# A change to a kernel

A Trainium2 kernel in Tile. Each change is traced through the code before it is run; then its result is given, and at the end why.

## The inputs

From the reference program:

~~~python
D_MODEL = 1024
BATCH = 1
SEQ = 256
DEPTH = 4
CHUNK = 64
N_MIXERS = 3
HEAD_DIM = 64
N_HEADS = D_MODEL // HEAD_DIM
D_FF = -(-8 * D_MODEL // (3 * 256)) * 256
RMS_EPS = 1e-6
ROPE_THETA = 10000.0
RW_DECAY_LORA = max(32, int(round(1.8 * D_MODEL ** 0.5 / 32)) * 32)
RW_AAA_LORA = max(32, int(round(1.8 * D_MODEL ** 0.5 / 32)) * 32)
RW_MV_LORA = max(32, int(round(1.3 * D_MODEL ** 0.5 / 32)) * 32)
RW_GATE_LORA = max(32, int(round(0.6 * D_MODEL ** 0.8 / 32)) * 32)
RW_GN_EPS = HEAD_DIM * 1e-5
SB_QBLOCK = 128
DS_TOPK_MAX = 256
DS_IDX_HEADS = 8
DS_IDX_DIM = 64
DS_QBLOCK = CHUNK
DS_IN_WIDTH = 3 * D_MODEL + DS_IDX_HEADS * DS_IDX_DIM + DS_IDX_DIM + DS_IDX_HEADS
N_RWKV = (DEPTH + 2) // 3
N_SB = (DEPTH + 1) // 3
N_DSA = DEPTH // 3
kernel_name = 'hybrid_rwkv7_stickbreak_dsa'
~~~

The reference program's inputs, by name, type and shape:

~~~text
x: float32 [1, 256, 1024]
norm_mix: float32 [4, 1024]
norm_ffn: float32 [4, 1024]
ffn_w_gu: float32 [4, 1024, 5632]
ffn_w_down: float32 [4, 2816, 1024]
rw_mix: float32 [2, 6, 1024]
rw_w_rkv: float32 [2, 3, 1024, 1024]
rw_w0: float32 [2, 1024]
rw_w1: float32 [2, 1024, 64]
rw_w2: float32 [2, 64, 1024]
rw_a0: float32 [2, 1024]
rw_a1: float32 [2, 1024, 64]
rw_a2: float32 [2, 64, 1024]
rw_g1: float32 [2, 1024, 160]
rw_g2: float32 [2, 160, 1024]
rw_v0: float32 [1, 1024]
rw_v1: float32 [1, 1024, 32]
rw_v2: float32 [1, 32, 1024]
rw_k_k: float32 [2, 1024]
rw_k_a: float32 [2, 1024]
rw_r_k: float32 [2, 16, 64]
rw_ln_w: float32 [2, 1024]
rw_ln_b: float32 [2, 1024]
rw_w_out: float32 [2, 1024, 1024]
sb_w_qkv: float32 [1, 1024, 3072]
sb_w_out: float32 [1, 1024, 1024]
ds_w_in: float32 [1, 1024, 3656]
ds_q_norm: float32 [1, 64]
ds_k_norm: float32 [1, 64]
ds_w_out: float32 [1, 1024, 1024]
~~~

## The kernel

This version passes the check below. Parts that the changes do not touch are left out, as marked.

~~~python
import collections
import heapq
import math
import random
from contextlib import ExitStack
import numpy as np
import concourse.bass as bass
import concourse.tile as tile
from concourse import mybir
from concourse._compat import with_exitstack
F32 = mybir.dt.float32
F32R = mybir.dt.float32r
BF16 = mybir.dt.bfloat16
AF = mybir.ActivationFunctionType
ALU = mybir.AluOpType
AX = mybir.AxisListType
PSUM = bass.MemoryType.PSUM
DRAM = bass.MemoryType.DRAM
P = 128
S = 256
D = 1024
NC = D // P
NF = 11
C = 64
NCH = S // C
HD = 64
NIDX = 8
NSEL = 64
GRAN = 2048
PIECE = 1024
RAWS = 3
TS = 8
XMS = 4
NEG = -1.0e30
TINY_SS = 1e-24
DECAY = -math.exp(-0.5)
VECS = (
# ... lines 38 to 42 left out
VIDX = {n: i for i, n in enumerate(VECS)}
CONSTS = [("ident", 128), ("bones", 128), ("center", 128), ("twice", 128), ("mstrict", 64), ("mincl", 64),
          ("ntri", 128), ("nones", 128), ("msb", 128),
          ("rot", 128), ("dupi", 128), ("dupr", 128), ("cos", 256), ("sin", 256)]
COFF = {}
_o = 0
for _n, _w in CONSTS:
    COFF[_n] = (_o, _w)
    _o += _w
NCONST = _o
CSPLIT = [0, COFF["ntri"][0], COFF["rot"][0], NCONST]
class Region:
    def __init__(self, p0, p1, cols, width):
        self.p0, self.p1 = p0, p1
        cols = np.asarray(cols).ravel()
        self.lo, self.hi = int(cols.min()), int(cols.max()) + 1
        self.mask = None
        if len(cols) < self.hi - self.lo or len(np.unique(cols)) < self.hi - self.lo:
            self.mask = np.zeros(width, bool)
            self.mask[cols] = True
    def meets(self, o):
        if self.p0 >= o.p1 or o.p0 >= self.p1 or self.lo >= o.hi or o.lo >= self.hi:
            return False
        if self.mask is None and o.mask is None:
            return True
        lo, hi = max(self.lo, o.lo), min(self.hi, o.hi)
        a = True if self.mask is None else self.mask[lo:hi]
        b = True if o.mask is None else o.mask[lo:hi]
        return bool(np.any(a & b))
    def covers(self, o):
        return self.mask is None and self.p0 <= o.p0 and self.p1 >= o.p1 and self.lo <= o.lo and self.hi >= o.hi
class Buf:
    def __init__(self, pool, shape, dtype, group, name, kind):
        self.pool, self.shape, self.dtype, self.group, self.name, self.kind = pool, list(shape), dtype, group, name, kind
        self.width = int(np.prod(shape[1:]))
        self.writes, self.reads, self.ops, self.roots = [], [], [], []
        self.real = self.slot = None
    def view(self):
        return View(self, (), 0, self.shape[0], np.arange(self.width).reshape(self.shape[1:]), self.dtype)
    def get(self):
        if self.real is None:
            kw = {} if self.slot is None else {"tag": self.slot, "bufs": 1}
            self.real = self.pool.tile(self.shape, self.dtype, name=self.name, **kw)
        return self.real
class View:
    def __init__(self, buf, steps, p0, p1, cols, dtype):
        self.buf, self.steps, self.p0, self.p1, self.cols, self.dtype = buf, steps, p0, p1, cols, dtype
    def _with(self, step, p0=None, p1=None, cols=None, dtype=None):
        return View(self.buf, self.steps + (step,), self.p0 if p0 is None else p0, self.p1 if p1 is None else p1,
                    self.cols if cols is None else cols, dtype or self.dtype)
    def __getitem__(self, idx):
        if not isinstance(idx, tuple):
            idx = (idx,)
        step = ("get", idx)
        if self.buf.kind == "dram":
            return self._with(step)
        a, b, _ = idx[0].indices(self.p1 - self.p0)
        return self._with(step, self.p0 + a, self.p0 + b, self.cols[idx[1:]])
    def rearrange(self, pattern, **sizes):
        step = ("rearrange", pattern, sizes)
        if self.buf.kind == "dram":
            return self._with(step)
        def parse(text):
            side, group = [], None
            for tok in text.replace("(", " ( ").replace(")", " ) ").split():
                if tok == "(":
                    group = []
                elif tok == ")":
                    side, group = side + [group], None
                elif group is not None:
                    group.append(tok)
                else:
                    side.append([tok])
            return side
        left, right = map(parse, pattern.split("->"))
        dims = []
        for g, n in zip(left[1:], self.cols.shape):
            known = int(np.prod([sizes.get(t, 1) for t in g]))
            dims += [(t, sizes.get(t, n // known if len(g) > 1 else n)) for t in g]
        names = [t for t, _ in dims]
        c = self.cols.reshape([n for _, n in dims])
        c = c.transpose([names.index(t) for g in right[1:] for t in g])
        size = dict(dims)
        return self._with(step, cols=c.reshape([int(np.prod([size[t] for t in g])) for g in right[1:]]))
    def to_broadcast(self, shape):
        return self._with(("to_broadcast", list(shape)), cols=np.broadcast_to(self.cols, shape[1:]))
    def bitcast(self, dtype):
        return self._with(("bitcast", dtype), dtype=dtype)
    def real(self):
        ap = self.buf.get()
        for step, *args in self.steps:
            if step == "get":
                ap = ap[args[0]]
            elif step == "rearrange":
                ap = ap.rearrange(args[0], **args[1])
            else:
                ap = getattr(ap, step)(*args)
        return ap
    def region(self):
        if self.buf.kind != "sbuf":
            return Region(0, 1, [0], 1)
        return Region(self.p0, self.p1, self.cols, self.buf.width)
    @property
    def size(self):
        return int(self.cols.size) if self.buf.kind != "dram" else 0
class Op:
    def __init__(self, eng):
        self.eng, self.instrs, self.cost, self.table, self.cols = eng, [], 0.0, None, 0.0
        self.preds, self.succs, self.alts, self.warmer, self.parts, self.lead = set(), [], {}, False, False, None
        self.end, self.bufs, self.ns, self.lag = 0.0, [], 0.0, 0.0
class Queue:
    def __init__(self, plan, name):
        self.plan, self.name = plan, name
    def __getattr__(self, method):
        return lambda *args, **kw: self.plan.record(self.name, method, args, kw)
TABLES = {AF.Ln: "natural_log_exp_and_others", AF.Exp: "natural_log_exp_and_others", AF.Sigmoid: "sigmoid_and_others",
          AF.Tanh: "sigmoid_and_others", AF.Silu: "silu_and_others"}
ALTS = {("any", "copy"): [("scalar", "copy"), ("vector", "tensor_copy")],
        ("any", "tensor_tensor"): [("vector", "tensor_tensor")],
        ("any", "memset"): [("gpsimd", "memset"), ("vector", "memset")]}
FORMS = {
# ... lines 164 to 171 left out
WINDOW, BUSY = 3413.0, 3300.0
WARMERS = 2
ROW = 3
GAP = 1100.0
RESERVES = (1, 2, 3, 4, 5, 6)
ROUNDS = 16
GAPS = (0.0, 1e3, 2e3, 5e3, 1e4, 3e4, 1e5)
SEEDS, SIGMA = (), 400.0
WAIT = {"tensor": 85.0, "vector": 55.0, "scalar": 40.0, "gpsimd": 40.0, "sync": 0.0}
SPLITS = ('K', 'K')
FREE = ("raw", "xm")
FIRST = ("xb_0", "wh_0", "wh_1", "wh_2", "wl_0", "wl_1", "wl_2", "QC_0", "SZ_0", "PR_0", "s0_0", "s1_0", "SA_0")
LINE = 128
LEAD = {"xb_0": 32, "wh_0": 0, "SZ_0": 32}
BIAS = {"vector": 2.0}
ALPHA, MARGIN = 4.0, 2000.0
SWITCH = 95.0
STICK = 1000.0
FULL, PART, TINY, TRANS = 218.0, 81.0, 30.0, 109.0
LATENCY = {"tensor": 200, "scalar": 130, "vector": 130, "gpsimd": 110, "sync": 2000}
# ... lines 192 to 224 left out
def _columns(method, out, ins):
    w, x = ins[:2]
    if method == "transpose":
        return x.size
    if w.dtype != F32:
        return x.size
    return 4 * x.size * (w.p1 - w.p0) / P * min(1.0, w.size / P) if w.size > 32 else 0.0
class Plan:
    def __init__(self):
        self.ops, self.bufs, self.unit_op, self.groups, self.stage = [], [], None, {}, 0
    def queue(self, name):
        return Queue(self, name)
    def tile(self, pool, shape, dtype, group, name, kind="sbuf"):
        b = Buf(pool, shape, dtype, group, name, kind)
        self.bufs.append(b)
        return b.view()
    def unit(self, at_once=1, ns=0.0):
        plan = self
        class Unit:
            def __enter__(self):
                plan.unit_op = Op("tensor")
                plan.unit_op.ns = ns
            def __exit__(self, *_):
                op, plan.unit_op = plan.unit_op, None
                op.cost /= at_once
                op.cost = op.ns or op.cost
                plan._add(op)
        return Unit()
    def _add(self, op):
        op.preds.discard(op)
        op.idx, op.stage = len(self.ops), self.stage
        self.ops.append(op)
# ... lines 257 to 311 left out
    def after(self, op, preds):
        op.preds |= set(preds)
    def in_turn(self, since, *names):
        ops = [o for o in self.ops[since:] if o.eng == "tensor" and o.instrs[0][1][0].buf.name.startswith(names)]
        for o in ops[1:]:
            o.lead = ops[0]
    def _lead(self):
        for o in self.ops:
            if o.lead is not None:
                o.rank = o.lead.rank - 1e-3 * (o.idx - o.lead.idx)
# ... lines 322 to 333 left out
        load, table, now, before = None, None, [], []
# ... lines 335 to 350 left out
        at = {o: i for i, o in enumerate(order)}
# ... lines 352 to 377 left out
    def _fits(self, order):
        at = {o: i for i, o in enumerate(order)}
        for g, bufs in self.placed.items():
            last = [(-1.0, -1.0)] * self.counts.get(g, 1)
            for b in sorted(bufs, key=lambda b: min(at[o] for o in b.ops)):
                k = min(range(len(last)), key=lambda i: last[i][0])
                if last[k][1] > min(at[o] for o in b.ops):
                    return False
                last[k] = max(o.end for o in b.ops), max(at[o] for o in b.ops)
        return True
# ... lines 388 to 391 left out
        slots = {g: {k: 0.0 for k in range(counts[g])} for g in self.grouped}
# ... lines 393 to 398 left out
        def push(o):
            for e in o.alts or (o.eng,):
                heapq.heappush(pending[e], (o.at, o.idx, o))
# ... lines 402 to 418 left out
        def take(want):
            for b, k in want:
                del slots[b.group][k]
                b.slot = f"{b.group}_{k}"
        def release(o):
            for b in o.bufs:
                b.left -= 1
                b.free_at = max(b.free_at, o.end + LATENCY[o.eng])
                if not b.left:
                    slots[b.group][int(b.slot.rsplit("_", 1)[1])] = b.free_at
                    wake(b.group, b.free_at)
        def wake(g, at):
            again, blocked[g] = blocked[g], []
            for w in again:
                if w.start is None:
                    w.at = max(w.at, at)
                    push(w)
        def filled(t):
            while recent and recent[0][0] <= t - 2 * WINDOW:
                recent.popleft()
            return sum(c * max(0.0, min(1.0, (e - t + WINDOW) / d)) for e, d, c in recent)
        def keep_warm(t):
            nonlocal parts
            w = Op("tensor")
            t, parts = t + (SWITCH if parts else 0.0), False
            w.start, w.idx, w.warmer = t, -1, True
            w.cost = WARMERS * 109.0 * (2 if filled(t) < 0.8 * BUSY else 1)
            out.append(w)
            recent.append((t + w.cost, w.cost, WARMERS * 256.0))
            free["tensor"] = t + w.cost
        def elsewhere(o, e, t, rank):
            here = t + o.alts[e][1] * BIAS.get(e, 1.0)
            for x in o.alts:
                if x != e:
                    busy = sum(q.cost for r, _, q in ready[x] if q.start is None and q is not o and r < rank)
                    if max(free[x], t) + busy + o.alts[x][1] * BIAS.get(x, 1.0) + (60 if x == "gpsimd" else 0) < here:
                        return True
            return False
        def sooner(o, e, t):
            c = o.alts[e][1] if o.alts else o.cost
            for at, _, q in pending[e]:
                if at < t + c and q.start is None and q.rank > o.rank + MARGIN and t + c - at > ALPHA * (at - t):
                    return True
            return False
# ... lines 463 to 506 left out
        done, stalled, force, row = 0, {}, False, 0
# ... lines 508 to 581 left out
    def _run(self, counts, order, seeds=()):
        self._place(counts, order, seeds)
        for reserve in RESERVES:
            r = self._schedule(counts, reserve)
            if r is not None:
                break
        first = self._first() + [r[0]]
        return r, [b - a for a, b in zip(first, first[1:])]
    def _first(self):
        return [0.0] + [min(o.start for o in self.ops if o.stage == k and o.eng == "tensor") for k in range(1, self.stage + 1)]
# ... lines 592 to 636 left out
    def _lat(o, s):
        if o.eng == s.eng:
            return 0.0 if not o.instrs or o.eng in ("tensor", "sync") else 140.0 if o.eng == "scalar" else 125.0
        if o.eng == "sync":
            return 2000.0 + o.lag
        return LATENCY[o.eng]
    def emit(self, nc, counts, warmer):
        def real(a):
            return a.real() if isinstance(a, View) else a
        ops = self.schedule(counts)
        at = 0
        for tag in FIRST:
            b = next(b for b in sorted((b for b in self.bufs if b.slot == tag and b.ops), key=lambda b: min(o.start for o in b.ops)))
            pad = (LEAD.get(tag, at % LINE) - at) % LINE
            if pad:
                b.pool.tile([P, pad // 4], F32, name=f"lead_{tag}")
# ... lines 653 to 663 left out
def trunk(ctx: ExitStack, tc: tile.TileContext, xT_in, vecs_in, wts, lora_in, consts_in, id32_in, outT, order, layers=None):
    nc = tc.nc
    ctx.enter_context(tc.manual_schedule())
    sb = ctx.enter_context(tc.tile_pool(name="sb", bufs=1))
    psum = ctx.enter_context(tc.tile_pool(name="psum", bufs=1, space=PSUM))
    dram = ctx.enter_context(tc.tile_pool(name="dram", bufs=1, space=DRAM))
    plan = Plan()
    pe, dve, act, pool, sp = (plan.queue(n) for n in ("tensor", "vector", "scalar", "gpsimd", "sync"))
    anye = plan.queue("any")
    unit = plan.unit
    def T(shape, group=None, name="t", dtype=F32):
        return plan.tile(sb, [P] + list(shape), dtype, group, name)
    def t1(name):
        return T([S], "t", name)
    def t2(name, dtype=F32):
        return T([2, S], "t2", name, dtype)
    def bank(name, group="ps"):
        return plan.tile(psum, [P, 512], F32, group, name, "psum")
# ... lines 682 to 686 left out
    one = T([P], "t", "one")
# ... lines 688 to 691 left out
    ct = {}
    def load_consts(k, place=None):
        ct[k] = T([CSPLIT[k + 1] - CSPLIT[k]], None, f"consts{k}") if place is None else place
        sp.dma_start(ct[k], consts_in[:, CSPLIT[k]:CSPLIT[k + 1]])
    def consts0():
        load_consts(0)
        pool.tensor_copy(identb, cst("ident"))
        anye.copy(bonesr, cst("bones"))
    def cst(name):
        o, w = COFF[name]
        k = max(i for i in range(3) if CSPLIT[i] <= o)
        return ct[k][:, o - CSPLIT[k]:o - CSPLIT[k] + w]
    def vec(name, c):
        return vt[:, VIDX[name], c:c + 1]
# ... lines 706 to 720 left out
    def f(ap):
        return ap.bitcast(F32)
    def piece(key, raw=None, parts=None):
        i = len(order)
        order.append(key)
        r = T([PIECE], "raw", f"raw{i}") if raw is None else raw
        sp.dma_start(r, wts[i])
        h, l = (T([PIECE], "wh", f"wh{i}", F32R), T([PIECE], "wl", f"wl{i}", F32R)) if parts is None else parts
        anye.copy(h, r)
        dve.tensor_tensor(l, r, f(h), op=ALU.subtract)
        return h, l
    def raw_piece(key):
        i = len(order)
        order.append(key)
        r = T([PIECE], "raw", f"raw{i}")
        sp.dma_start(r, wts[i])
        return r
    def mm3(out, w, x, start, stop):
        (wh, wl), (xh, xl) = w, x
        pe.matmul(out, wh, xh, start=start, stop=False)
        pe.matmul(out, wh, xl, start=False, stop=False)
        pe.matmul(out, wl, xh, start=False, stop=stop)
    def split(h, l, src):
        anye.copy(h, src)
        dve.tensor_tensor(l, src, f(h), op=ALU.subtract)
    def exact(out, w, x, hl):
        split(hl[0], hl[1], x)
        with unit():
            pe.matmul(out, w, hl[0], start=True, stop=False)
            pe.matmul(out, w, hl[1], start=False, stop=True)
    def v3(t, n):
        return t.rearrange("p (k m) -> p k m", k=n)
    def ab(t):
        return t.rearrange("p (a b) -> p a b", a=2)
    def flat(t):
        return t.rearrange("p a b -> p (a b)")
    def add2(t, o, eng=anye):
        eng.copy(t, o[:, S:])
        dve.tensor_tensor(t, o[:, :S], t, op=ALU.add)
    def gemm1(key, x, name, group="g", raw=None, parts=None):
        out = bank(name, group)
        wh, wl = [v3(t, NC) for t in piece(key, raw, parts)]
        for c in range(NC):
            with unit():
                pe.matmul(out, wh[:, c], flat(x[:, c]), start=(c == 0), stop=False)
                pe.matmul(out[:, :S], wl[:, c], x[:, c, 0], start=False, stop=(c == NC - 1))
        return out
    def gemm2(key, xs, name):
        out = bank(name, "g")
        for c in range(NC):
            if c % 4 == 0:
                wh, wl = [v3(t, 4) for t in piece(key + (c // 4,))]
            with unit():
                for i in range(2):
                    sl = slice(i * P, (i + 1) * P)
                    mm3(out[:, i * S:(i + 1) * S], (wh[:, c % 4, sl], wl[:, c % 4, sl]), xs(c),
                        start=(c == 0 and i == 0), stop=(c == NC - 1 and i == 1))
        return out
# ... lines 779 to 822 left out
    def rsqrt_of(ss, w, name, scale, bias):
        m, a, r = t1(name + "m")[:, :w], t1(name + "a")[:, :w], t1(name)[:, :w]
        act.activation(a, ss, AF.Ln, bias=bias, scale=scale)
        log = plan.ops[-1]
        dve.tensor_scalar(m, ss, scale, 1e-6, op0=ALU.mult, op1=ALU.add)
        plan.after(plan.ops[-1], [log])
        act.activation(r, a, AF.Exp, scale=-0.5)
        act.activation(a, r, AF.Square)
        dve.scalar_tensor_tensor(a, a, -0.5, m, op0=ALU.mult, op1=ALU.mult)
        dve.scalar_tensor_tensor(r, a, 1.5, r, op0=ALU.add, op1=ALU.mult)
        return r
    def rstd_bcast(summed=False):
        if summed:
            ss = nstate["ss"]
        else:
            ss, sq = bank("ss"), t1("ssq")
            anye.tensor_tensor(sq, nstate["acc"][:, 0], nstate["acc"][:, 1], op=ALU.add)
            exact(ss[:, :S], onesr, sq, [T([S], "t", "ssr", F32R) for _ in range(2)])
        return rsqrt_of(ss[:, :S], S, "rstd", 1.0 / D, eps_rms)
    def rstd_col(rs):
        r, d = t1("rstdc")[:, :2], t1("rstdd")
        for tb in range(2):
            sl = slice(tb * P, (tb + 1) * P)
            dve.tensor_tensor(d[:, sl], rs[:, sl], cst("ident"), op=ALU.mult)
            act.activation(d[:, sl], d[:, sl], AF.Copy, accum_out=r[:, tb:tb + 1])
        return r
    def xg_of():
        x = nstate["xg"]
        return lambda c: (x[:, c, 0], x[:, c, 1])
    def ffn(layer, after):
        x = nstate["xg"]
        rsb = None
        hs = [v.rearrange("p (i k a s) -> p i k a s", i=n, k=2, a=2)
              for v, n in ((T([4096], g, "h", F32R), 4) for g in ("SA", "SZ", "PR"))]
        ring = T([6, PIECE], "QC", "wring", F32R)
        def place(n):
            return {"parts": (ring[:, n // 2 % 3], ring[:, 3 + n // 2 % 3]) if n % 2 else None}
        for i in range(NF):
# ... lines 861 to 865 left out
            if i == 0:
                rsb = rstd_bcast()[:, None, :].to_broadcast([P, 2, S])
            dve.tensor_tensor(gs, gs, rsb, op=ALU.mult)
            act.activation(gs, gs, AF.Silu)
# ... lines 870 to 875 left out
            h = hs[i // 4][:, i % 4]
            act.copy(h[:, :, 0], us)
            dve.tensor_tensor(h[:, :, 1], us, f(h[:, :, 0]), op=ALU.subtract)
        n, since = 0, len(plan.ops)
        for m in range(NC):
# ... lines 881 to 893 left out
            if m % 2:
                after(m // 2)
    halves = ((0, slice(0, 64), slice(64, 128)), (1, slice(64, 128), slice(0, 64)))
    def c4(ap):
        return ap.rearrange("p (c t) -> p c t", c=NCH)
    def c8(ap):
        return (flat(ap) if len(ap.cols.shape) == 2 else ap).rearrange("p (c t) -> p c t", c=2 * NCH)
    def pairs(t, p):
        t = t[:, p:p + 2]
        return t.rearrange("p n c t -> p (n c) t") if len(t.cols.shape) == 3 else t.rearrange("p n c k t -> p (n c) k t")
    def qc(ap):
        return ap.rearrange("p a b -> p (a b)")
    def rwkv(j, layer, after):
# ... lines 907 to 911 left out
        mu = t1("mu")[:, :4 * NC].rearrange("p (a i c) -> p a i c", a=2, i=2)
        g = vt[:, VIDX[f"nm{layer}"], :][:, None].to_broadcast([P, 2, NC])
        dve.tensor_tensor(mu[:, 1], vt[:, VIDX[f"mw{j}"]:VIDX[f"ma{j}"] + 1, :], g, op=ALU.mult)
        dve.tensor_tensor(mu[:, 0], g, mu[:, 1], op=ALU.subtract)
        w1a1 = [lw[:, o:o + 1024].rearrange("p (c i m) -> p c i m", c=NC, i=2) for o in (0, 4096, 5120)]
        for i in range(2):
            m = mu[:, i].rearrange("p i c -> p c i")[:, :, :, None].to_broadcast([P, NC, 2, 64])
            dve.tensor_tensor(w1a1[1 + i], w1a1[0], m, op=ALU.mult)
        la = bank("lora_in")
# ... lines 921 to 925 left out
        rs = rstd_bcast(True)
        pre, prx = T([4104], "SA", "pre"), T([2, NC, S], "SZ", "prx", F32R)
        h, dh = v3(pre[:, :NC * (S + 1)], NC), v3(pre[:, 2056:2056 + NC * S], NC)
        xr = [prx[:, i] for i in range(2)]
        sk, sk2, sv_ = [n in SPLITS[j] for n in "kKv"]
        kx = T([2, NC, S], "PR", "kx", F32R) if sk or sk2 else None
        xk = None if sk else T([NC, S], "s0" if sk2 or not sv_ else "PR", "xk")
        anye.memset(h[:, :, 0:1], 0.0)
        def mix(t, name, c):
            dve.scalar_tensor_tensor(t, dh[:, c, :], vec(f"{name}{j}", c), h[:, c, 1:], op0=ALU.mult, op1=ALU.add)
        def xm(name, c):
            t = T([S], "xm", "xm")
            mix(t, name, c)
            return t
        def product(key, x, name):
            out = bank(name, "g")
            for c in range(NC):
                if c % 4 == 0:
                    w = v3(raw_piece(key + (c // 4,)), 4)
                with unit():
                    for i in range(2):
                        pe.matmul(out[:, i * S:(i + 1) * S], w[:, c % 4, i * P:(i + 1) * P], x[:, c, :],
                                  start=(c == 0 and i == 0), stop=(c == NC - 1 and i == 1))
            return out
# ... lines 950 to 974 left out
        for b in range(2):
            anye.copy(flat(k_[:, b]), kacc[b])
        for b in range(2, 4):
            if sk or sk2:
                anye.copy(flat(k_[:, b]), gemm2(("rk", j, b), lambda c: (kx[:, 0, c], kx[:, 1, c]), "kp"))
            else:
                anye.copy(flat(k_[:, b]), product(("rk", j, b), xk, "kp"))
        def kps(p):
            return k_[:, p // 2, p % 2, :]
        lar, tl = t2("lar"), T([S], "sqa", "tl")
        dve.tensor_tensor(lar, ab(la), rs[:, None, :].to_broadcast([P, 2, S]), op=ALU.mult)
        dve.tensor_tensor(lar[:, 0, 1:], lar[:, 0, 1:], lar[:, 1, :S - 1], op=ALU.add)
        act.activation(tl[:64], lar[:64, 0], AF.Tanh)
        anye.copy(tl[64:], lar[64:, 0])
        EF = T([2, NC, S], "xb", "EF")
        Et, Ft = EF[:, 0], EF[:, 1]
# ... lines 991 to 1001 left out
        for c in range(NC):
            if c % 2 == 0:
                x = t2("xr")
            mix(x[:, c % 2], "mr", c)
            if c % 2:
                split(xr[0][:, c - 1:c + 1], xr[1][:, c - 1:c + 1], x)
        xv = [T([NC, S], g, "xv", F32R) for g in ("s0", "s1")] if sv_ else T([NC, S], "s1", "xv")
        sg = T([2, S], "sq", "sg")
# ... lines 1010 to 1033 left out
        gv = t1("gv")
        anye.copy(gv[:n], pgb[:n, :S])
        pgb = bank("g1s")
        pe.matmul(pgb[:n, :S], cst("twice")[:n, :n], gv[:n], start=True, stop=True)
        anye.copy(sga, pga[:, :S])
        anye.copy(sgb if j == 1 else sgb[:64], pgb[:, :S] if j == 1 else pgb[:64, :S])
        Dt, dc = T([NC, NCH, C + 1], "s6", "Dt"), T([NC, NCH], "dc", "dc")
        anye.memset(Dt[:, :, :, 0:1], 1.0)
        PR = T([NC, NCH, 2, C], "PR", "PR")
        for p in range(0, NC, 2):
            L = t2("L")
            dve.tensor_tensor_scan(flat(L), flat(chmask), flat(Et[:, p:p + 2]), 0.0, op0=ALU.mult, op1=ALU.add)
            act.activation(pairs(Dt, p)[:, :, 1:], c8(L), AF.Exp, scale=DECAY)
            di = t2("di")
            act.activation(di, L, AF.Exp, scale=-DECAY)
            am = t2("am")
            for q in range(2):
                anye.affine(am[:, q], Ft[:, p + q, :], vec(f"ka{j}", p + q), omka[:, j, p + q:p + q + 1])
            dve.tensor_tensor(Et[:, p:p + 2], am, di, op=ALU.mult)
            dve.tensor_tensor(Ft[:, p:p + 2], Ft[:, p:p + 2], di, op=ALU.mult)
        for n in range(4):
            rp = gemm2(("rr", j, n), lambda c: (xr[0][:, c], xr[1][:, c]), "rp")
            dve.tensor_tensor(pairs(PR, 2 * n)[:, :, 1], c8(rp), pairs(Dt, 2 * n)[:, :, 1:], op=ALU.mult)
        QC = T([NC, NCH, 3, C], "QC", "QC")
        kks = T([NC], "kks", "kks")
        dve.tensor_scalar(kks, vt[:, VIDX[f"kk{j}"], :], 2.0 ** 10, None, op0=ALU.mult)
        for p in range(0, NC, 2):
            sq = t2("ksq")
            for q in range(2):
                act.activation(sq[:, q], kps(p + q), AF.Square, scale=vec(f"kk{j}", p + q))
            ssp = bank("kss")
            pe.matmul(ssp, cst("bones"), flat(sq), start=True, stop=True)
            sd = t2("ksd")
            anye.over(flat(sd), ssp, TINY_SS, lim[:, 0:1])
            act.activation(sd, sd, AF.Ln, bias=lim[:, 1:2], scale=2.0 ** 20)
            act.activation(sd, sd, AF.Exp, scale=-0.5)
            kk = t2("kk")
            for q in range(2):
                dve.scalar_tensor_tensor(kk[:, q], kps(p + q), kks[:, p + q:p + q + 1], sd[:, q], op0=ALU.mult, op1=ALU.mult)
            dve.tensor_tensor(pairs(PR, p)[:, :, 0], c8(kk), pairs(Dt, p)[:, :, :C], op=ALU.mult)
            dve.tensor_tensor(pairs(QC, p)[:, :, ::2], c8(kk)[:, :, None].to_broadcast([P, 2 * NCH, 2, C]),
                              c8(Ft[:, p:p + 2])[:, :, None].to_broadcast([P, 2 * NCH, 2, C]), op=ALU.mult)
            dve.tensor_tensor(pairs(QC, p)[:, :, 1], c8(k_[:, p // 2]), c8(Et[:, p:p + 2]), op=ALU.mult)
        pool.tensor_copy(dc, Dt[:, :, :, C])
        def slots(p, c, hh):
            return qc(QC[halves[hh][1], p, c, hh ^ p % 2:(hh ^ p % 2) + 2, :])
        SB = [T([2, NCH, 4, 2, C], g, "SB") for g in ("SA", "SZ")]
        masks = ct[0][:, COFF["mstrict"][0]:COFF["mstrict"][0] + 2 * C]
        masks = masks.rearrange("p (a t) -> p a t", a=2)[:, None].to_broadcast([P, NCH, 2, C])
        ident = cst("ident")
        for p in range(NC):
            o = bank("sc"), bank("sc")
            with unit(2):
                for c in range(NCH):
                    for hh, r, rb in halves:
                        pe.matmul(o[hh][:, c * P:(c + 1) * P], slots(p, c, hh), qc(PR[r, p, c, :, :]),
                                  start=True, stop=True)
            for hh in range(2):
                dve.tensor_tensor(SB[p // 4][:, hh ^ p % 2, :, p % 4], o[hh].rearrange("p (c a t) -> p c a t", c=NCH, a=2), masks, op=ALU.mult)
        E = T([32, 32], "wh", "E")
        for k in range(2):
            for g in range(4):
                r = slice(g * 32, (g + 1) * 32)
                anye.copy(E[r, :, 16 * k:16 * k + 16], SB[k][r, g // 2, :, :, 0, g % 2 * 32:g % 2 * 32 + 32].rearrange("p c a t -> p t (c a)"))
        inv = T([2, 32, 32], "s7", "inv")
        A, XI = inv[:, 0], inv[:, 1]
        sp.dma_start(XI, id32_in)
        dve.transpose(qc(A), qc(E))
        xtmp = T([S], "xtmp", "xtmp")
        for i in range(31):
            t = xtmp[:, :(i + 1) * (31 - i)].rearrange("p (b a) -> p b a", a=i + 1)
            a = A[:, i + 1:, i:i + 1].to_broadcast([P, 31 - i, i + 1])
            b = XI[:, i:i + 1, :i + 1].to_broadcast([P, 31 - i, i + 1])
            dve.tensor_tensor(t, a, b, op=ALU.mult)
            dve.tensor_tensor(XI[:, i + 1:, :i + 1], XI[:, i + 1:, :i + 1], t, op=ALU.subtract)
        XT = T([32, C], "s0", "XT")
        for r in (slice(32, 64), slice(96, P)):
            anye.memset(XT[r, :, :32], 0.0)
        xd = T([32, 32], "wl", "xd")
        dve.transpose(xd.rearrange("p u i -> p i u"), XI.rearrange("p t i -> p i t"))
        xw = T([32, 32], "wh", "xw")
        dve.transpose(xw.rearrange("p u t -> p t u"), XI)
        for g in (1, 3, 0, 2):
            r = slice(g * 32, (g + 1) * 32)
            anye.copy(XT[r, :, g % 2 * 32:g % 2 * 32 + 32], xw[r])
        pr = T([NC, S], "s6", "pr")
        for p in range(0, NC, 2):
            dve.tensor_tensor(c8(pr[:, p:p + 2]), pairs(PR, p)[:, :, 1], pairs(QC, p)[:, :, 1], op=ALU.mult)
        act.activation(sga, sga, AF.Sigmoid)
        act.activation(sgb[:64], sgb[:64], AF.Sigmoid)
        lg = [T([S], "xm", "lg") for i in range(4)]
        for i in range(4):
            sp.dma_start(lg[i], lora_in[j][:, 4096 + i * S:4096 + (i + 1) * S])
            plan.after(plan.ops[-1], [mixed])
        lg1 = T([2 * S], "sqa", "lg1")
        sp.dma_start(lg1, lora_in[j][:, 5120:5120 + 2 * S])
        def second(out, p, r0, stop):
            r = slice(r0 + (p % 2) * 32, r0 + (p % 2) * 32 + 32)
            pe.matmul(out, lg1[r, (p // 2) * P:(p // 2 + 1) * P], sgb[r], start=(r0 > 0), stop=stop)
        for n in range(4):
            vp = gemm2(("rv", j, n), lambda c: (xv[0][:, c], xv[1][:, c]), "vp") if sv_ else product(("rv", j, n), xv, "vp")
            vps = ab(vp)
            Vn = vfirst[n]
            if j == 0:
                anye.copy(Vn, vps)
                continue
            pv_ = bank("pv"), bank("pv")
# ... lines 1141 to 1146 left out
            dve.tensor_tensor(d_, Vn, vps, op=ALU.subtract)
            dve.tensor_tensor(d_, d_, sv, op=ALU.mult)
            dve.tensor_tensor(Vn, d_, vps, op=ALU.add)
        for p in range(0, NC, 2):
            o = bank("qct"), bank("qct")
            with unit(2, 560.0):
                for q in range(2):
                    for c in range(NCH):
                        for hh, r, rb in halves:
                            pe.transpose(o[hh][:, q * S + c * C:q * S + (c + 1) * C], slots(p + q, c, hh), ident[r, hh * 64:hh * 64 + 64])
            for hh in range(2):
                anye.copy(pairs(QC, p)[:, :, hh], c8(o[hh]))
        UVt = T([2, NC, NCH, C], "xb", "UV")
        UV = [UVt[:, hh] for hh in range(2)]
        BV = QC[:, :, :, 2, :]
        for p in range(0, NC, 2):
            if p % 4 == 0:
                o = bank("vtok"), bank("vtok")
                with unit(1, 990.0):
                    for n in range(2):
                        for c in range(NCH):
                            for q in range(2):
                                for hh, r, rb in halves:
                                    pe.matmul(o[q][r if q else rb, n * S + c * C:n * S + (c + 1) * C],
                                              vfirst[p // 2 + n][r, q, c * C:(c + 1) * C], cst("center")[r, hh * 64:hh * 64 + 64],
                                              start=True, stop=True)
                for q in range(2):
                    for hh, r, rb in halves:
                        anye.copy(UV[hh][rb, p + q:p + q + 3:2], o[q][rb, :].rearrange("p (n c t) -> p n c t", n=2, c=NCH))
            o = bank("bv")
            with unit(1, 980.0):
                for q in range(2):
                    for c in range(NCH):
                        for hh, r, rb in halves:
                            pe.matmul(o[r, q * S + c * C:q * S + (c + 1) * C], SB[p // 4][rb, hh, c, p % 4 + q, 0, :],
                                      UV[hh][rb, p + q, c, :], start=True, stop=True)
            anye.copy(pairs(BV, p), c8(o))
        for p in range(0, NC, 2):
            prs = t2("prs")
            for q in range(2):
                anye.scale(prs[:, q], pr[:, p + q], vec(f"rk{j}", p + q))
            bn = bank("bn")
            exact(bn, bonesr, flat(prs), [flat(t2("prhl", F32R)) for _ in range(2)])
            dve.tensor_tensor(pr[:, p:p + 2], ab(bn), vfirst[p // 2], op=ALU.mult)
        gT = T([NC, S], "s7", "gT")
        for p in range(0, NC, 2):
            pg = bank("pg"), bank("pg")
            with unit():
                for i in range(2):
                    pe.matmul(pg[i][:, :S], lg[p // 2][:, i * P:(i + 1) * P], sga, start=True, stop=False)
                for i in range(2):
                    second(pg[i][:, :S], p + i, 0, True)
            for i in range(2):
                anye.copy(gT[:, p + i, :], pg[i][:, :S])
        def combine(k, c0):
            X, xr_, x = XT[:, 16 * k + 4 * c0:16 * k + 4 * c0 + 8], xw[:, 16 * k + 4 * c0:16 * k + 4 * c0 + 8], xd[:, 16 * k + 4 * c0:16 * k + 4 * c0 + 8]
            z, zs, z2 = bank("cmb1"), t1("zs"), bank("cmb2")
            with unit(1, 540.0):
                for c in range(2 * NCH):
                    for lo in (0, 64):
                        hi = lo + 32
                        pe.matmul(z[hi:hi + 32, c * 32:(c + 1) * 32], SB[k][lo:hi, lo // 64, c0 + c // 4, c % 4, 0, 32:],
                                  x[lo:hi, c], start=True, stop=True)
            for hi in (32, 96):
                anye.copy(zs[hi:hi + 32], z[hi:hi + 32, :S])
            with unit(1, 540.0):
                for c in range(2 * NCH):
                    for lo in (0, 64):
                        hi = lo + 32
                        pe.matmul(z2[lo:hi, c * 32:(c + 1) * 32], zs[hi:hi + 32, c * 32:(c + 1) * 32],
                                  xr_[hi:hi + 32, c], start=True, stop=True)
            for lo in (0, 64):
                anye.scale(X[lo:lo + 32, :, 32:], z2[lo:lo + 32, :S].rearrange("p (c t) -> p c t", c=2 * NCH), -1.0)
        class Chain:
            def __init__(self, p0):
                self.p0, self.Sp = p0, None
                self.Y = [bank("Y", "ps" if p0 >= 4 else "g") for i in range(2)]
            def step(self, c):
                p0, Sp, Y = self.p0, self.Sp, self.Y
                if c == 0:
                    u0 = BV[:, p0:p0 + 4, 0]
                else:
                    a = bank("pS"), bank("pS")
                    u0 = v3(t1("u0"), 4)
                    with unit(1, 290.0):
                        for n in range(2):
                            for q in range(2):
                                for hh, r, rb in halves:
                                    pe.matmul(a[q][rb if q else r, n * C:(n + 1) * C], PR[r, p0 + 2 * n + q, c, 0, :], Sp[r, 2 * n + q, :],
                                              start=True, stop=True)
                    for q in range(2):
                        dve.tensor_tensor(u0[:, q::2], ab(a[q][:, :2 * C]), BV[:, p0 + q:p0 + 4:2, c], op=ALU.add)
                    with unit(1, 514.0):
                        for q in range(4):
                            for hh, r, rb in halves:
                                pe.matmul(Y[q // 2][r, (q % 2) * S + c * C:(q % 2) * S + (c + 1) * C], Sp[r, q, :], PR[r, p0 + q, c, 1, :],
                                          start=False, stop=False)
                a = bank("xu")
                with unit(1, 514.0):
                    for q in range(4):
                        for hh, r, rb in halves:
                            pe.matmul(a[r, q * C:(q + 1) * C], XT[r, 4 * p0 + 4 * c + q, :], u0[r, q, :],
                                      start=True, stop=True)
                for hh, r, rb in halves:
                    anye.scale(UV[hh][r, p0:p0 + 4, c, :], v3(a[r, :4 * C], 4), -1.0)
                if c < NCH - 1:
                    a = bank("qu")
                    Sn = v3(t1("Sn"), 4)
                    with unit(1, 514.0):
                        for q in range(4):
                            for hh, r, rb in halves:
                                pe.matmul(a[rb if q % 2 else r, q * C:(q + 1) * C], QC[:, p0 + q, c, hh ^ q % 2, :], UV[hh][:, p0 + q, c, :],
                                          start=True, stop=True)
                    d = dc[:, p0:p0 + 4, c:c + 1].to_broadcast([P, 4, C])
                    if c == 0:
                        dve.tensor_tensor(Sn, v3(a[:, :4 * C], 4), d, op=ALU.mult)
                    else:
                        dve.tensor_tensor(Sn, v3(a[:, :4 * C], 4), Sp, op=ALU.add)
                        dve.tensor_tensor(Sn, Sn, d, op=ALU.mult)
                    self.Sp = Sn
                with unit(1, 514.0):
                    for q in range(4):
                        for hh, r, rb in halves:
                            pe.matmul(Y[q // 2][rb if q % 2 else r, (q % 2) * S + c * C:(q % 2) * S + (c + 1) * C], UV[hh][:, p0 + q, c, :],
                                      SB[p0 // 4][:, hh, c, q, 1, :], start=(c == 0 and q % 2 == 0),
                                      stop=(c == NCH - 1 and q % 2 == 1))
        def post1(p, Y, yhl):
            sq = t1("ysq")
            act.activation(sq, Y, AF.Square)
            vb = bank("vb")
            pe.matmul(vb[:, :S], cst("bones"), sq, start=True, stop=True)
            sd = t1("ysd")
            act.activation(sd, vb[:, :S], AF.Ln, bias=eps_gn, scale=1.0 / HD)
            act.activation(sd, sd, AF.Exp, scale=-0.5)
            dve.tensor_tensor(sd, Y, sd, op=ALU.mult)
            anye.affine(sd, sd, vec(f"lw{j}", p), vec(f"lb{j}", p))
            anye.tensor_tensor(sd, sd, pr[:, p], op=ALU.add)
            anye.tensor_tensor(sd, sd, gT[:, p], op=ALU.mult)
            split(yhl[:, 0, p % 4, :], yhl[:, 1, p % 4, :], sd)
# ... lines 1286 to 1299 left out
        for k in range(2):
            for c in range(0, NCH, 2):
                combine(k, c)
        for half in range(2):
            ch = Chain(4 * half)
            for c in range(NCH):
                ch.step(c)
            yhl = T([2, 4, S], f"s{1 - half}", "yhl", F32R)
# ... lines 1308 to 1329 left out
    def pv(o, v, vcol, ats):
        with unit(2):
            for tb in range(2):
                for hh in range(2):
                    pe.matmul(o[hh * 64:hh * 64 + 64, tb * P:S], v[:, tb, vcol + hh * 64:vcol + hh * 64 + 64],
                              ats[hh][:, tb * S:S + tb * P], start=(tb == 0), stop=(tb == 1))
    def stick(layer, after):
        xs, x = xg_of(), nstate["xg"]
        sbt, sbu = T([4096], "SA", "sbt"), T([4096], "SZ", "sbu")
        load_consts(1, sbu[:, 3072:3072 + CSPLIT[2] - CSPLIT[1]])
        msb, ntri = T([P], "kc0", "msb", BF16), T([P], "kc1", "ntri", F32R)
        pool.tensor_copy(msb, cst("msb"))
        anye.copy(ntri, cst("ntri"))
        ohl = [T([2, 4, S], f"s{h}", "ohl", F32R) for h in range(2)]
        qk_, es_ = T([8, 2, S], "QC", "qk"), T([5, 2, W3], "PR", "e")
        vt_ = sbu[:, :2048].rearrange("p (a b s) -> p a b s", a=2, b=2)
        ats_ = sbt[:, :8 * W3].rearrange("p (a b h w) -> p a b h w", a=2, b=2, h=2)
# ... lines 1347 to 1390 left out
    def dsa(layer, after):
        xs = xg_of()
        sbt, sbu = T([4096], "SA", "sbt"), T([4096], "SZ", "sbu")
        load_consts(2, sbt[:, 3072:3072 + CSPLIT[3] - CSPLIT[2]])
        cosb = cst("cos")[:, None, :].to_broadcast([P, 2, S])
        sinb = cst("sin")[:, None, :].to_broadcast([P, 2, S])
        cols = (slice(0, P), slice(P, W3))
        ohl = [T([2, 4, S], f"s{h}", "ohl", F32R) for h in range(2)]
        qa_, qk_ = T([8, 2, S], "QC", "qa"), T([8, 2, S], "PR", "qk")
        vt_ = sbu[:, :2048].rearrange("p (a b s) -> p a b s", a=2, b=2)
        prs_ = T([5, W3], "s6", "prs")
# ... lines 1402 to 1404 left out
        rotr = T([P], "kc1", "rotr", F32R)
        anye.copy(rotr, cst("rot"))
        ips = [gemm2(("di", 0), xs, "qi")]
        rs = rstd_bcast()
        rsc = rstd_col(rs)
        rsb = rs[:, None, :].to_broadcast([P, 2, S])
        ips.append(gemm2(("di", 1), xs, "qi"))
        wh, wl = [v3(t, 8) for t in piece(("dk",))]
        o = bank("kiwi")
# ... lines 1414 to 1419 left out
        def flat2(t):
            return [flat(t[:, i]) for i in range(2)]
        def rope(b, a, name, hl):
            ro = bank(name)
            if hl is None:
                pe.matmul(ro, cst("rot"), flat(a), start=True, stop=True)
            else:
                exact(ro, rotr, flat(a), flat2(hl))
            anye.tensor_tensor(b, a, cosb, op=ALU.mult)
            dve.tensor_tensor(a, ab(ro), sinb, op=ALU.mult)
            dve.tensor_tensor(b, b, a, op=ALU.add)
# ... lines 1431 to 1448 left out
        wi = ab(wi)
        sc = w_[:, 0]
        for hI in range(NIDX):
            if hI % 2 == 0:
# ... lines 1453 to 1462 left out
            for tb in range(2):
                if hI == 0:
                    dve.tensor_scalar(sc[:, cols[tb]], re[:, cols[tb]], wi[:, tb, hI:hI + 1], None, op0=ALU.mult)
                else:
                    dve.scalar_tensor_tensor(sc[:, cols[tb]], re[:, cols[tb]], wi[:, tb, hI:hI + 1], sc[:, cols[tb]],
                                             op0=ALU.mult, op1=ALU.add)
        anye.memset(sc[:64, 64:128], -3.0e38)
        anye.memset(sc[:64, P + 192:], -3.0e38)
        m8 = t1("m8")
        for r in range(NSEL // 8):
            for tb in range(2):
                s_, m = sc[:, cols[tb]], m8[:, tb * 8:(tb + 1) * 8]
                dve.max(m, s_)
                dve.match_replace(s_, m, s_, -3.3e38)
# ... lines 1477 to 1530 left out
    def prep_for(s):
        if s is None:
            return lambda j: sp.dma_start(outT[:, 2 * j:2 * j + 2, :], xt[j])
        kind, i = s
        return lambda j: prep_chunk(j, f"nf{i}" if kind == "ffn" else f"nm{i}", kind != "rwkv")
# ... lines 1536 to 1540 left out
        after = prep_for(subs[k + 1] if k + 1 < len(subs) else None)
# ... lines 1542 to 1545 left out
    wx = sb.tile([P, S], BF16, name="warm_x")
    nc.vector.memset(wx, 1.0)
    wo = psum.tile([P, 512], F32, name="warm_o")
    plan.emit(nc, {"ps": 5, "g": 2, "xm": XMS, "raw": RAWS, "wh": 3, "wl": 3, "t": TS, "t2": 5},
              lambda: [nc.tensor.matmul(wo[:, :S], wx[:, :P], wx, start=True, stop=True) for _ in range(WARMERS)])
def _rows(w, r0, nr, c0, n):
    return w[r0:r0 + nr * P, c0:c0 + n].reshape(nr, P, n).transpose(1, 0, 2).reshape(P, nr * n)
def _pad(a, w, rows=P):
    out = np.zeros((rows, w), np.float32)
    out[:a.shape[0], :a.shape[1]] = a
    return out
# ... lines 1557 to 1563 left out
        at = [divmod(b, 2 * NF) for b in range(NC * n, NC * n + NC)]
# ... lines 1565 to 1588 left out
def _subs(layers=None):
    subs = []
    for i in range(4):
        subs.append(("rwkv" if i % 3 == 0 else "stick" if i == 1 else "dsa", i))
        subs.append(("ffn", i))
    return subs if layers is None else [subs[i] for i in layers]
def _npieces(layers=None):
    return sum({"rwkv": 32, "stick": 32, "dsa": 37, "ffn": 66}[k] for k, _ in _subs(layers))
def _lora(d, j):
    w1, w2, a1, a2 = (d[k][j] for k in ("rw_w1", "rw_w2", "rw_a1", "rw_a2"))
    g1, g2, v1, v2 = d["rw_g1"][j], d["rw_g2"][j], d["rw_v1"][0], d["rw_v2"][0]
    last = np.zeros((4, 32, PIECE), np.float32)
    for k, w in enumerate((g2[128:], v2)):
        for i in range(2):
            last[2 * k + i, :, :D // 2] = w.reshape(32, NC, P)[:, i::2].reshape(32, D // 2)
    return np.concatenate([_rows(np.concatenate([w1, a1], 1), 0, 8, 0, 128), np.concatenate([w2, a2], 0),
                           _rows(g1, 0, 8, 0, 128), _rows(np.concatenate([g1[:, 128:], g1[:, 128:], v1, v1], 1), 0, 8, 0, 128),
                           g2[:128], last.reshape(P, PIECE)], 1)
NLORA = 1024 * 6
def _vectors(d):
    def ch(v):
        return np.asarray(v).reshape(NC, P).T
# ... lines 1611 to 1621 left out
    for k, n in (("qn", "ds_q_norm"), ("kn", "ds_k_norm")):
        v[k] = np.repeat(np.tile(d[n][0], 2)[:, None], NC, 1)
# ... lines 1624 to 1652 left out
_ARGS = ("xT", "vecs", "wts", "lora", "consts", "id32")
def _build(nc, layers=None):
    shapes = {"xT": (P, NC, S), "vecs": (P, len(VECS), NC), "wts": (_npieces(layers), P, PIECE), "lora": (2, P, NLORA),
              "consts": (P, NCONST), "id32": (P, 32, 32)}
    args = [nc.dram_tensor(f"in_{n}_dram", shapes[n], F32, kind="ExternalInput").ap() for n in _ARGS]
    args.append(nc.dram_tensor("out_0_dram", (P, NC, S), F32, kind="ExternalOutput").ap())
    order = []
    with tile.TileContext(nc) as tc:
        trunk(tc, *args, order, layers=layers)
    assert len(order) == shapes["wts"][0]
    return order
def _arrays(d, order):
    x = np.asarray(d["x"])[0]
    a = {
        "xT": np.ascontiguousarray(x.T.reshape(NC, P, S).transpose(1, 0, 2)),
        "vecs": _vectors(d),
        "wts": np.stack([_piece(d, k) for k in order]),
        "lora": np.stack([_lora(d, j) for j in range(2)]),
        "consts": _constants(),
        "id32": np.ascontiguousarray(np.broadcast_to(np.eye(32, dtype=np.float32), (P, 32, 32))),
    }
    return {f"in_{n}_dram": a[n] for n in _ARGS}
def kernel(**inputs):
    import concourse.bacc as _bacc
    from concourse.bass_utils import run_bass_kernel_spmd as _run
    d = {k: np.asarray(v) for k, v in inputs.items()}
    nc = _bacc.Bacc("TRN2", target_bir_lowering=False, num_devices=1)
    order = _build(nc)
    r = _run(nc, [_arrays(d, order)], core_ids=[0])
    o = np.asarray(r.results[0]["out_0_dram"])
    return np.ascontiguousarray(o.transpose(1, 0, 2).reshape(D, S).T)[None]
~~~

## The check

Each version is built for the chip and then run in the instruction-level simulator with its race detector on. The run must end, and the outputs must be finite and agree with the reference within bounds. A version can fail by a data race, a semaphore race, a deadlock, NaN or inf, wrong values, a read of memory that it has not written, or a refusal by the build. The simulator fills memory that was never written with NaN and refuses most reads of bytes that still belong to an earlier tile. Tile gives a tile its slot at its first write; tiles of one tag take their slots in the order in which the code first writes them, while other ready work may be reordered; a deadlock over slots is found when the kernel is built.

## Change 1, to the kernel above

~~~diff
--- before.py
+++ after.py
@@ -1051,9 +1051,6 @@
                 anye.affine(am[:, q], Ft[:, p + q, :], vec(f"ka{j}", p + q), omka[:, j, p + q:p + q + 1])
             dve.tensor_tensor(Et[:, p:p + 2], am, di, op=ALU.mult)
             dve.tensor_tensor(Ft[:, p:p + 2], Ft[:, p:p + 2], di, op=ALU.mult)
-        for n in range(4):
-            rp = gemm2(("rr", j, n), lambda c: (xr[0][:, c], xr[1][:, c]), "rp")
-            dve.tensor_tensor(pairs(PR, 2 * n)[:, :, 1], c8(rp), pairs(Dt, 2 * n)[:, :, 1:], op=ALU.mult)
         QC = T([NC, NCH, 3, C], "QC", "QC")
         kks = T([NC], "kks", "kks")
         dve.tensor_scalar(kks, vt[:, VIDX[f"kk{j}"], :], 2.0 ** 10, None, op0=ALU.mult)
@@ -1077,24 +1074,28 @@
         pool.tensor_copy(dc, Dt[:, :, :, C])
         def slots(p, c, hh):
             return qc(QC[halves[hh][1], p, c, hh ^ p % 2:(hh ^ p % 2) + 2, :])
-        SB = [T([2, NCH, 4, 2, C], g, "SB") for g in ("SA", "SZ")]
-        masks = ct[0][:, COFF["mstrict"][0]:COFF["mstrict"][0] + 2 * C]
-        masks = masks.rearrange("p (a t) -> p a t", a=2)[:, None].to_broadcast([P, NCH, 2, C])
+        mask = [ct[0][:, COFF[m][0]:COFF[m][0] + C][:, None, None].to_broadcast([P, NCH, 2, C]) for m in ("mstrict", "mincl")]
         ident = cst("ident")
-        for p in range(NC):
-            o = bank("sc"), bank("sc")
-            with unit(2):
-                for c in range(NCH):
-                    for hh, r, rb in halves:
-                        pe.matmul(o[hh][:, c * P:(c + 1) * P], slots(p, c, hh), qc(PR[r, p, c, :, :]),
-                                  start=True, stop=True)
-            for hh in range(2):
-                dve.tensor_tensor(SB[p // 4][:, hh ^ p % 2, :, p % 4], o[hh].rearrange("p (c a t) -> p c a t", c=NCH, a=2), masks, op=ALU.mult)
+        def scores(a, group):
+            SB = T([2, 2, NCH, 4, C], group, f"SB{a}")
+            for p in range(0, NC, 2):
+                o = bank("sc"), bank("sc")
+                with unit(1, 1050.0):
+                    for q in range(2):
+                        for c in range(NCH):
+                            for hh, r, rb in halves:
+                                pe.matmul(o[hh ^ q][:, q * S + c * C:q * S + (c + 1) * C], slots(p + q, c, hh), PR[r, p + q, c, a, :],
+                                          start=True, stop=True)
+                for hh in range(2):
+                    dve.tensor_tensor(SB[:, p // 4, hh, :, p % 4:p % 4 + 2], o[hh].rearrange("p (q c t) -> p c q t", q=2, c=NCH),
+                                      mask[a], op=ALU.mult)
+            return SB
+        S0 = scores(0, "SA")
         E = T([32, 32], "wh", "E")
         for k in range(2):
             for g in range(4):
                 r = slice(g * 32, (g + 1) * 32)
-                anye.copy(E[r, :, 16 * k:16 * k + 16], SB[k][r, g // 2, :, :, 0, g % 2 * 32:g % 2 * 32 + 32].rearrange("p c a t -> p t (c a)"))
+                anye.copy(E[r, :, 16 * k:16 * k + 16], S0[r, k, g // 2, :, :, g % 2 * 32:g % 2 * 32 + 32].rearrange("p c a t -> p t (c a)"))
         inv = T([2, 32, 32], "s7", "inv")
         A, XI = inv[:, 0], inv[:, 1]
         sp.dma_start(XI, id32_in)
@@ -1116,6 +1117,10 @@
         for g in (1, 3, 0, 2):
             r = slice(g * 32, (g + 1) * 32)
             anye.copy(XT[r, :, g % 2 * 32:g % 2 * 32 + 32], xw[r])
+        for n in range(4):
+            rp = gemm2(("rr", j, n), lambda c: (xr[0][:, c], xr[1][:, c]), "rp")
+            dve.tensor_tensor(pairs(PR, 2 * n)[:, :, 1], c8(rp), pairs(Dt, 2 * n)[:, :, 1:], op=ALU.mult)
+        S1 = scores(1, "SZ")
         pr = T([NC, S], "s6", "pr")
         for p in range(0, NC, 2):
             dve.tensor_tensor(c8(pr[:, p:p + 2]), pairs(PR, p)[:, :, 1], pairs(QC, p)[:, :, 1], op=ALU.mult)
@@ -1178,7 +1183,7 @@
                 for q in range(2):
                     for c in range(NCH):
                         for hh, r, rb in halves:
-                            pe.matmul(o[r, q * S + c * C:q * S + (c + 1) * C], SB[p // 4][rb, hh, c, p % 4 + q, 0, :],
+                            pe.matmul(o[r, q * S + c * C:q * S + (c + 1) * C], S0[rb, p // 4, hh, c, p % 4 + q, :],
                                       UV[hh][rb, p + q, c, :], start=True, stop=True)
             anye.copy(pairs(BV, p), c8(o))
         for p in range(0, NC, 2):
@@ -1205,7 +1210,7 @@
                 for c in range(2 * NCH):
                     for lo in (0, 64):
                         hi = lo + 32
-                        pe.matmul(z[hi:hi + 32, c * 32:(c + 1) * 32], SB[k][lo:hi, lo // 64, c0 + c // 4, c % 4, 0, 32:],
+                        pe.matmul(z[hi:hi + 32, c * 32:(c + 1) * 32], S0[lo:hi, k, lo // 64, c0 + c // 4, c % 4, 32:],
                                   x[lo:hi, c], start=True, stop=True)
             for hi in (32, 96):
                 anye.copy(zs[hi:hi + 32], z[hi:hi + 32, :S])
@@ -1268,7 +1273,7 @@
                     for q in range(4):
                         for hh, r, rb in halves:
                             pe.matmul(Y[q // 2][rb if q % 2 else r, (q % 2) * S + c * C:(q % 2) * S + (c + 1) * C], UV[hh][:, p0 + q, c, :],
-                                      SB[p0 // 4][:, hh, c, q, 1, :], start=(c == 0 and q % 2 == 0),
+                                      S1[:, p0 // 4, hh, c, q, :], start=(c == 0 and q % 2 == 0),
                                       stop=(c == NCH - 1 and q % 2 == 1))
         def post1(p, Y, yhl):
             sq = t1("ysq")
~~~

### Trace

1. The diff, hunk by hunk.
- Hunk 1 removes the `rp = gemm2(("rr", j, n), ...)` loop that writes `PR[..., 1]` and reads `xr` (tile `prx`, group "SZ") and `Dt` (group "s6").
- Hunk 2 replaces `SB` (two tiles, "SA" and "SZ") and `masks` with `mask[a]` and `scores(a, group)`: one tile `[2, 2, NCH, 4, C]` per call, two "ps" banks per pair. It calls `S0 = scores(0, "SA")` and makes `E` read `S0`.
- Hunk 3 puts the `rp` loop after the `XT` copies, then calls `S1 = scores(1, "SZ")`.
- Hunks 4 and 5 make the `bv` matmul and `combine` read `S0`.
- Hunk 6 makes the `Y` matmul read `S1`.

2. Layout. The old index was `SB[k][:, hh, c, p%4, a, t]`. The new one is `Sa[:, k, hh, c, p%4, t]`. Both shapes hold 2·4·4·2·64 = 2·2·4·4·64 = 4096 fp32 per partition, so "SA" and "SZ" do not grow.

3. Values of the scores. The old code put head `hh` of block `p` into `o[hh]` and stored it at index `hh ^ p % 2`. In the new code `p` is even, so block `p+q` has parity `q`, and the matmul writes `o[hh ^ q]` at columns `q*S + c*C`.
- p=0, q=0, c=0: hh=0 goes to `o[0][:, 0:64]`, hh=1 to `o[1][:, 0:64]`.
- p=2, q=1, c=2: hh=0 goes to `o[1][:, 384:448]`. The evacuation for index 1 stores it at `SB[:, 0, 1, 2, 3]`. The old index was 0 ^ 1 = 1, which matches.
- p=6, q=1, c=3: hh=1 goes to `o[0][:, 448:512]` and is stored at `SB[:, 1, 0, 3, 3]`. The old index was 1 ^ 1 = 0, which matches.

Each bank gets all 512 columns on 128 partitions, since `slots` is 128 columns wide. The view `"p (q c t) -> p c q t"` has shape [4, 2, 64], as do the output slice and `mask[a]`. `mstrict` and `mincl` are adjacent 64-wide entries of `CONSTS`, so `mask[0]` and `mask[1]` are the two halves of the old `masks`. The DVE op has one PSUM input and three free dims. Every matmul has `start=True, stop=True`, so cleared bits harm no open sum.

4. Readers. `S0[r, k, g // 2, :, :, ...]` is [4, 4, 32], and `(c a)` merges strides 256 and 64 cleanly. `S0[rb, p // 4, hh, c, p % 4 + q, :]`, `S0[lo:hi, k, lo // 64, ...]` and `S1[:, p0 // 4, hh, c, q, :]` all map index for index onto the old reads. `S0` reads `PR[r, p+q, c, 0, :]`, which the `kk` loop writes earlier. `S1` reads `PR[..., 1, :]`, which the moved loop writes just before it. Both `scores` calls come before the `anye.copy(pairs(QC, p)[:, :, hh], ...)` that overwrites `QC`, so `slots` still reads the untransposed data.

5. Moved reads and single-slot groups. The moved loop reads `Dt` ("s6") before `pr = T([NC, S], "s6", "pr")`, and it reads `prx` ("SZ") before `S1` takes "SZ". Could a slot cycle form? `S1`'s first write needs `prx` released. The last readers of `prx` are the four `rp` gemms, which need "g", "raw", "wh" and "wl" slots. `xw` holds one of 3 "wh" slots and `xd` one of 3 "wl" slots until `combine`, and `E` is freed after its transpose. That leaves two slots of each for `piece`. `schedule`, `_place` and `room` are partly left out, so nothing more is claimed; the printed counts show no cycle. The `order` list records keys as they are traced and `_arrays` builds `wts` from it, so the reordered pieces still match. The piece count stays 32.

6. PE neighbours in the new unit. `slots(p + q, c, hh)` and `PR[r, ...]` start at partition 0 for hh=0 and at 64 for hh=1. With K=64 these are two different row tiles, each writing all 128 output partitions. The old code sent hh=0 always to `o[0]` and hh=1 always to `o[1]`, so each bank saw a single row tile. The new issue order for one `p` is:
- q=0, c=0: rows 0 to `o[0]`, then rows 64 to `o[1]`; the same pair repeats for c=1 and c=2.
- q=0, c=3: rows 0 to `o[0][:, 192:256]`, then rows 64 to `o[1][:, 192:256]`.
- q=1, c=0: rows 0 to `o[0 ^ 1] = o[1][:, 256:320]`, then rows 64 to `o[0][:, 256:320]`.

The 8th matmul (rows 64–127) and the 9th (rows 0–63) are therefore adjacent. Both write bank `o[1]`, over all four quadrants.

7. Does anything order that pair? Both lie inside one `with unit(1, 1050.0)`, so no other instruction stands between them. Their columns are disjoint, so no data dependency links them. Two TensorE instructions get queue order only under Tile, and this does not cover different row tiles writing one bank. The Trainium skill, "TensorE: Matmul & The Clock Gate", states that matmuls start and end in program order but that those in different row groups run concurrently, a few nanoseconds apart. The Trainium skill, "PSUM — Partial Sum Buffer", states that different row tiles cannot access one bank at the same time and that software must synchronise them. It also reports a collision measured at 4 or more fp32 columns per matmul; these write 64. No printed line closes the suspicion.

8. Do the unchanged units show that such neighbours are tolerated?
- `vtok`: q=0 writes rows 0 to `o[0][64:]` and rows 64 to `o[0][:64]`. Then q=1 writes rows 0 to `o[1][:64]` and rows 64 to `o[1][64:]`. The next trip writes rows 0 to `o[0][64:]`. Each bank × quadrant pair keeps one row tile throughout.
- `pS`: `a[0][r]` comes from rows `r` and `a[1][rb]` from rows `r`, again one row tile per quadrant and bank.
- `qct`: `o[hh]` goes by row tile.
- `bv`: `o[r]` always comes from rows `rb`.

Within each of these units a bank × quadrant has one row tile. `Y` mixes 64-row matmuls with full 128-row ones, which share rows and sit in separate units. The new `scores` is the place where two disjoint row tiles meet in one bank × quadrant back to back.

9. Weighing. Values, shapes, first writes and space all close in steps 2 to 4. A slot deadlock at build is possible but not shown by the printed counts. The row-tile conflict of step 6 is fixed by the loop order inside one unit. It occurs on every schedule, first at layer 0 in `scores(0, "SA")`, p=0, between (q=0, c=3, hh=1) and (q=1, c=0, hh=0) on `o[1]`. The forecast is a PSUM bank conflict reported as a data race.

Verdict before the run: it fails with a data race (chance of passing: 22 in 100).

### Result

The version failed with a data race.

~~~text
PsumBankConflict: PSUM bank conflict (core 0): PE WRITE(sc_693) and the earlier PE WRITE(sc_693) both use PSUM bank 2, partitions 0-31, and nothing orders them: the earlier instruction is PE instruction #325 and engine PE is only synchronized with PE instructions through #271. PSUM collision: two Tensor Engine matmuls from different row tiles (stationary operands at SBUF partitions 64 and 0, tiling mode 64x128) write the same PSUM bank quadrant (partitions 0-127 and 0-127) without ordering. The PE array runs different row tiles of one tiling mode concurrently; on trn2 this is NRT error 1004 (PSUM_COLLISION) at 4 or more fp32 columns per matmul and silently wrong sums at 1-2 columns.
Prior Instruction I-700 :  PE Matmult out=[dt.float32@sc_693_set+192:[[512, 128], [1, 64]]] in=[dt.float32@PR_688_set+262528:[[4096, 64], [1, 64]], dt.float32@QC_561_set+393856:[[6144, 64], [1, 128]]] start_tensor_calc=True stop_tensor_calc=True tile_size=(64, 128) tile_position=(64, 0) 
Current Instruction I-701 :  PE Matmult out=[dt.float32@sc_693_set+256:[[512, 128], [1, 64]]] in=[dt.float32@PR_688_set+512:[[4096, 64], [1, 64]], dt.float32@QC_561_set+832:[[6144, 64], [1, 128]]] start_tensor_calc=True stop_tensor_calc=True tile_size=(64, 128) tile_position=(0, 0) 
~~~

## Trying a fix

Step 6 of the trace found this fault: I-700 (rows 64, columns 192 to 255) and I-701 (rows 0, columns 256 to 319) are its 8th and 9th matmuls, both into one `sc_693` bank. A repair must return each bank to one row tile, `o[hh]`, and apply the parity at evacuation.

~~~diff
--- before.py
+++ after.py
@@ -1075,5 +1075,5 @@
         def slots(p, c, hh):
             return qc(QC[halves[hh][1], p, c, hh ^ p % 2:(hh ^ p % 2) + 2, :])
-        mask = [ct[0][:, COFF[m][0]:COFF[m][0] + C][:, None, None].to_broadcast([P, NCH, 2, C]) for m in ("mstrict", "mincl")]
+        mask = [ct[0][:, COFF[m][0]:COFF[m][0] + C][:, None].to_broadcast([P, NCH, C]) for m in ("mstrict", "mincl")]
         ident = cst("ident")
         def scores(a, group):
@@ -1085,9 +1085,10 @@
                         for c in range(NCH):
                             for hh, r, rb in halves:
-                                pe.matmul(o[hh ^ q][:, q * S + c * C:q * S + (c + 1) * C], slots(p + q, c, hh), PR[r, p + q, c, a, :],
+                                pe.matmul(o[hh][:, q * S + c * C:q * S + (c + 1) * C], slots(p + q, c, hh), PR[r, p + q, c, a, :],
                                           start=True, stop=True)
                 for hh in range(2):
-                    dve.tensor_tensor(SB[:, p // 4, hh, :, p % 4:p % 4 + 2], o[hh].rearrange("p (q c t) -> p c q t", q=2, c=NCH),
-                                      mask[a], op=ALU.mult)
+                    for q in range(2):
+                        dve.tensor_tensor(SB[:, p // 4, hh ^ q, :, p % 4 + q], c4(o[hh][:, q * S:(q + 1) * S]),
+                                          mask[a], op=ALU.mult)
             return SB
         S0 = scores(0, "SA")
~~~

`o[0]` now receives only rows 0-63 and `o[1]` only rows 64-127, and a reused bank waits for its evacuation. The four [4, 64] products land at index `hh ^ q`, block `p % 4 + q`, as the readers expect. There are 16 more vector operations per rwkv layer, so the planned schedule shifts. A slot trouble from the shifted schedule, or a later race that the first fault hid, since the first run ended early, remains possible, but no printed line shows one. Chance of passing: 83 in 100.

The patched version passed the check.

The pass confirms that one row tile per bank removes the conflict, and that values and slots hold in the patched version, which was not run on a chip. The patch cures the fault. It gives up the paired evacuation: each bank takes two vector operations of 256 columns. The cause's "must return" to `o[hh]` is too strong: a separate bank for each `hh` and `q` would also keep one row tile per bank.

## Why change 1 failed

The rule that decides the case comes from the Trainium skill, "PSUM — Partial Sum Buffer": different row tiles may not write one bank at the same time, and software must order them. Before the change, `o[hh]` tied each bank of a unit to one row tile. A chip would likely be harmed too: these matmuls write more columns than the 4 at which that page reports error 1004 (not run).

The trace in hindsight. Step 6 decided it, by running the issue order across the change from q=0 to q=1. Step 7 supplied the rule. Step 5 rested on the partly left-out `schedule`, `_place` and `room`, and said so; the build found no slot deadlock, and the patched version passed with the moved loop in place. The index mapping of steps 3 and 4 was not compared in the failing run, which stopped before any output. The patched version keeps that mapping at the stores and in the readers, and its values agree with the reference.

To carry over. When a change alters which PSUM bank a row-tiled matmul (one of 32 or 64 rows) writes, list the matmuls in issue order with the start partition of their operands and their bank and quadrants, including the pair at each loop boundary. Two matmuls from different row tiles of one tiling mode in one bank and quadrant, adjacent or not, can collide when nothing orders them beyond the queue, even when their columns are disjoint.
